# A change to a kernel

A Trainium2 kernel in raw Bass. Each change is traced through the code before it is run; then its result is given, and at the end why.

## The inputs

From the reference program:

~~~python
D_MODEL = 1024
BATCH = 1
SEQ = 256
DEPTH = 2
HEAD_DIM = 64
A_Q_HEADS = 8
A_KV_HEADS = 2
A_BLOCK = 128
WINDOW = 128
ROPE_THETA = 10000.0
B_HEADS = 8
GRID_W = 64
NA_MAX_KH = 8
NA_KW = 16
NA_QBLOCK_W = 16
NA_SPAN_W = 2 * NA_KW
A_Q_DIM = A_Q_HEADS * HEAD_DIM
A_KV_DIM = A_KV_HEADS * HEAD_DIM
B_DIM = B_HEADS * HEAD_DIM
ATTN_IN = A_Q_DIM + 2 * A_KV_DIM + 3 * B_DIM
ATTN_OUT = A_Q_DIM + B_DIM
SSM_D_INNER = 2 * D_MODEL
SSM_HEAD_DIM = 64
SSM_HEADS = SSM_D_INNER // SSM_HEAD_DIM
SSM_GROUPS = 8
SSM_STATE = 128
SSM_CONV = 5
SSM_CHUNK = 128
SSM_CONV_DIM = SSM_D_INNER + 2 * SSM_GROUPS * SSM_STATE
SSM_IN = SSM_D_INNER + SSM_CONV_DIM + 2 * SSM_HEADS
D_FF = 4 * D_MODEL
DN_ALPHA = (2 * DEPTH) ** 0.25
DN_BETA = (8 * DEPTH) ** -0.25
LN_EPS = 1e-5
RMS_EPS = 1e-5
NEG_INF = -1e30
N_ATTN_LAYERS = (DEPTH + 1) // 2
N_SSM_LAYERS = DEPTH // 2
EPS = 1e-6
BLOCK_Q = 128
RET_HEADS = 4
RET_DK = 64
RET_DV = 128
RET_CHUNK = 128
FOX_HEADS = 4
FOX_DH = 128
MLA_HEADS = 4
def setup_inputs(seed=0):
    out = dict(first_inputs(seed))
    for name, value in second_inputs(seed + 1).items():
        if name != "x":
            out[name + "_2"] = value
    return out
def setup_inputs(seed=0):
    import zlib
    import numpy as np
    out = dict(_drawn_inputs(seed))
    spreads = {}
    factors = {'attn_sink': 8.0,
     'attn_rpb': 5.934,
     'ssm_conv_b': 3.34,
     'ssm_D': 3.925,
     'mla_q_norm_g_2': 8.0,
     'mla_kv_norm_g_2': 5.379,
     'gate_b_2': 8.0,
     'router_grp_b_2': 5.941,
     'router_exp_b_2': 8.0}
    for name, (base, spread) in spreads.items():
        noise = np.random.default_rng([zlib.crc32(name.encode()), seed]).standard_normal(out[name].shape)
        drawn = base * np.exp(spread * noise) if base else spread * noise
        out[name] = __import__('jax').numpy.asarray(drawn.astype(out[name].dtype))
    for name, factor in factors.items():
        out[name] = (out[name] * factor).astype(out[name].dtype)
    return out
~~~

## The kernel

This version passes the check below. Parts that the changes do not touch are left out, as marked.

~~~python
from contextlib import ExitStack
import numpy as np
import concourse.bass as bass
from concourse import mybir
F32 = mybir.dt.float32
I32 = mybir.dt.int32
ALU = mybir.AluOpType
ACT = mybir.ActivationFunctionType
AX = mybir.AxisListType.X
P = 128
T = 256
D = 1024
# ... lines 13 to 26 left out
    def at(self, *key):
        if self.counting:
            return []
        return self.known[key]
class Counted:
    def then_inc(self, sem, n=1):
        return self
# ... lines 34 to 39 left out
class Engine:
# ... lines 41 to 43 left out
    def stage(self, name):
        self.sem = f"{self.name}_{name}"
    def wait_ge(self, *events):
        need = {}
        for ev in events:
            for sem, value in ev if isinstance(ev, list) else [ev] if ev else []:
                need[sem] = max(need.get(sem, 0), value)
        for sem, value in need.items():
            if self.past.get(sem, 0) < value:
                self.past[sem] = value
                self.e.wait_ge(self.sems[sem], value)
    def then_inc(self, ins, *keys):
        self.n[self.sem] = self.n.get(self.sem, 0) + 1
        ins.then_inc(self.sems[self.sem], 1)
        ev = (self.sem, self.n[self.sem])
        for key in keys:
            self.board.put(key if isinstance(key, tuple) else (key,), ev)
        return ev
# ... lines 62 to 68 left out
    def mm(self, o, lhsT, rhs, start, stop):
        return self.e.matmul(o, lhsT=lhsT, rhs=rhs, start=start, stop=stop, skip_group_check=True)
# ... lines 71 to 74 left out
    def ts(self, o, i, s1, s2, op0, op1=None):
# ... lines 76 to 80 left out
    def tt(self, o, a, b, op):
        return self.e.tensor_tensor(o, a, b, op)
    def cp(self, o, i):
        if self.name == "act":
            return self.e.copy(o, i)
        return self.e.tensor_copy(o, i)
# ... lines 87 to 90 left out
class Places:
# ... lines 92 to 98 left out
    def take(self, key, hold=False):
# ... lines 100 to 107 left out
    def drop(self, key):
        self.turn.append(self.home[key])
    def of(self, key):
        return self.bufs[self.home.get(key, 0)]
class Arena:
    def __init__(self, ap, size):
        self.ap, self.size, self.pos = ap, size, 0
    def get(self, *shape):
        n = 1
        for s in shape:
            n *= s
        a = self.ap[:, self.pos:self.pos + n]
        self.pos += n
        assert self.pos <= self.size, (self.pos, self.size)
        if len(shape) == 2:
            a = a.rearrange("p (a b) -> p a b", a=shape[0])
        if len(shape) == 3:
            a = a.rearrange("p (a b c) -> p a b c", a=shape[0], b=shape[1])
        return a
def build(nc, d, out, consts):
    with ExitStack() as ctx:
        board = Board()
        at = board.at
        def sb(name, shape, dt=F32):
            return ctx.enter_context(nc.sbuf_tensor(name, shape, dt))
        psb = [ctx.enter_context(nc.psum_tensor(f"ps{i}", [P, 512], F32))[:, :] for i in range(8)]
        banks = Places(psb)
# ... lines 135 to 137 left out
        XT = XTGB[:, 0:2048].rearrange("p (c t) -> p c t", c=8)
# ... lines 139 to 142 left out
        FIRST = ("maska", "ropec", "ropes")
# ... lines 144 to 147 left out
        ASZ = 32072
        TOP = ASZ - 3 * SLAB
        arena = Arena(sb("arena", [P, ASZ])[:, :], ASZ)
        arena.pos = ASZ - sum(consts[name] for name in FIRST)
        for name in FIRST:
            C[name] = arena.get(consts[name])
        BLOCK1 = ASZ - sum(consts[name] for name in FIRST)
# ... lines 155 to 159 left out
        for name in ("x0", "x1", "aq0", "aq1", "aq2", "aq3", "ident", "rope", "consts", "c", "pos", "gb", "sink", "maska", "ssmp", "late", "keep", "half0", "half1", "half2", "half3", "ada_b", "cols", "mod", "gate_b",
                     "fox_fb", "mla_g", "abias", "router_b", "rw", "srow", "se0", "se1", "se2", "out"):
            sems[name] = ctx.enter_context(nc.semaphore("s_" + name))
        for i in range(NRING + 6):
            sems[f"ring{i}"] = ctx.enter_context(nc.semaphore(f"s_ring{i}"))
        for e in ("pe", "act", "dve", "pool"):
            for st in STAGES:
                sems[f"{e}_{st}"] = ctx.enter_context(nc.semaphore(f"s_{e}_{st}"))
        for e in ("pe", "act", "pool"):
            for l in range(2):
                sems[f"{e}_gen{l}"] = ctx.enter_context(nc.semaphore(f"s_{e}_gen{l}"))
        for l in range(2):
            for j in range(3):
                sems[f"gen{l}_w{j}"] = ctx.enter_context(nc.semaphore(f"s_gen{l}_w{j}"))
            sems[f"gen{l}_x"] = ctx.enter_context(nc.semaphore(f"s_gen{l}_x"))
# ... lines 175 to 177 left out
        def load(sp, key, src, kc, n, hold=False):
            i, was = ring.take(key, hold)
            if was is not None:
                sp.wait_ge(at("free", was))
            shape[key] = (kc, n)
            sp.landed(sp.e.dma_start(ring.bufs[i][:, 0:kc * n], src), f"ring{i}", ("w", key))
        def slab(sp, key, name, off, kc, n, hold=False):
            load(sp, key, d[name][off:off + P * kc * n].rearrange("(p f) -> p f", p=P), kc, n, hold)
        def slabs_in_halves(sp, keys, name, offs, kc, n, by_chunk, sem):
            place = {}
            for h in range(2):
                for j, (key, off) in enumerate(zip(keys, offs)):
                    if h == 0:
                        place[key], was = ring.take(key)
                        if was is not None:
                            sp.wait_ge(at("free", was))
# ... lines 194 to 204 left out
        def load_behind_halves(sp, keys, name, offs, kc, n):
            place = {}
            for h in range(2):
                for key, off in zip(keys, offs):
# ... lines 209 to 212 left out
                    sp.wait_ge(at("free" if h else "free half", was))
# ... lines 214 to 216 left out
        def weights(key):
            kc, n = shape[key]
            return ring.of(key)[:, 0:kc * n].rearrange("p (c n) -> p c n", c=kc)
        def bank(pe, *key, hold=False):
            i, was = banks.take(key, hold)
            if was is not None:
                pe.wait_ge(at("read", *was))
            return psb[i]
        def ps_of(*key):
            return banks.of(key)
        def bcast(src):
            return src.partition_broadcast(P)
        def gemm_t1(pe, key, s, n, t, ready=None, kcs=8, xt=XT, mid=None):
            w = weights(s)
# ... lines 231 to 238 left out
            pe.then_inc(ins, (*key, t), *([("free", s)] if t else []))
# ... lines 240 to 242 left out
        def gemm_f(pe, key, s, nf, kcs=8, xt=XT, also=None, mid=None):
            w = weights(s)
            for f in range(0, nf, 2):
# ... lines 246 to 253 left out
                pe.then_inc(ins, (*key, f // 2), *([("free", s)] if f == nf - 2 else []))
# ... lines 255 to 265 left out
        def turned(e, key, t, dst, n, done):
            for c0 in range(0, n, 4):
                m = min(4, n - c0)
                e.wait_ge(at(*key, t, c0))
                ins = e.cp(dst[:, c0:c0 + m, t * P:(t + 1) * P],
                           ps_of(*key, t, c0)[:, 0:m * P].rearrange("p (a b) -> p a b", a=m))
                e.then_inc(ins, ("read", *key, t, c0), *([done] if c0 + m == n else []))
# ... lines 273 to 313 left out
        def norm_v(v, n, t, k):
# ... lines 315 to 322 left out
            return v.then_inc(v.ts(X[:, t, :], X[:, t, :], lmv[:, t, 0:1], lrs[:, t:t + 1], ALU.subtract, ALU.mult),
# ... lines 324 to 336 left out
        def rstd(pool, o, before, *done):
            pool.wait_ge(before, at("half"))
            return pool.then_inc(pool.tt(o, o, C["half"][:, 0:o.shape[-1]], ALU.pow), *done)
# ... lines 340 to 343 left out
        def rope(v, ps, nh, ctab, stab, outs, tmp, reads, done):
# ... lines 345 to 348 left out
            s1 = stab[:, 0:32].unsqueeze(1).to_broadcast([P, nh, 32])
            s2 = stab[:, 32:64].unsqueeze(1).to_broadcast([P, nh, 32])
            v.then_inc(v.tt(a, ps, cb, ALU.mult), *reads)
            v.then_inc(v.tt(b[:, :, 0:32], ps[:, :, 32:64], s1, ALU.mult), *reads)
            k = v.then_inc(v.tt(b[:, :, 32:64], ps[:, :, 0:32], s2, ALU.mult), *reads)
            v.wait_ge(k)
            for o in outs:
                k = v.then_inc(v.tt(o, a, b, ALU.add), *done)
# ... lines 357 to 360 left out
        def in_pool(pool):
# ... lines 362 to 372 left out
            pool.landed(pool.e.dma_start(posi, d["positions"]), "pos", "pos")
            next_gb(pool, "ln1_g", "ln1_b", 0, 0, "ln1")
            for i in range(3):
                for j, name in enumerate(("_g", "_b")):
                    pool.landed(pool.e.dma_start(lncol[:, i, j, :], d[("ln1", "ln2")[i % 2] + name][i // 2:i // 2 + 1, :]
                                                 .rearrange("a (q c) -> (a q) c", c=8)), "cols", "lncol")
            for l in range(2):
                for j, name in enumerate(("norm1_g", "norm2_g")):
# ... lines 381 to 392 left out
        def x_half_turned(e, t, c0):
            e.wait_ge(at("xt", 0, t, c0))
            ins = e.cp(XT[:, c0:c0 + 4, t * P:(t + 1) * P], ps_of("xt", 0, t, c0).rearrange("p (a b) -> p a b", a=4))
# ... lines 396 to 401 left out
        arena.pos = 0
        qT, kT = arena.get(4, T), arena.get(2, T)
        qbT, kbT = arena.get(4, T), arena.get(4, T)
        vA, vB = arena.get(2, P), arena.get(2, 512)
# ... lines 406 to 408 left out
        rot_tmp = arena.get(1024)
        a_s = [arena.get(512) for _ in range(4)]
        a_p = [arena.get(512) for _ in range(4)]
# ... lines 412 to 420 stand in the diff
            shape["aq"] = (8, 512)
            src = d["attn_w_in"][0:P * SLAB].rearrange("(p f) -> p f", p=P)
            for j in range(4):
                f = slice(j * 1024, (j + 1) * 1024)
                if j == 3:
                    sp.landed(sp.e.dma_start(X[:, 1, :], d["x"][P:T, :]), "x1", ("x0", 1))
                sp.landed(sp.e.dma_start(ring.bufs[i][:, f], src[:, f]), f"aq{j}", ("aq w", j))
            slab(sp, "akv", "attn_w_in", P * 4096, 8, 256)
            for j in range(3):
                slab(sp, f"ab{j}", "attn_w_in", P * (6144 + 4096 * j), 8, 512)
            sp.landed(sp.e.dma_start(abias, d["attn_bias"].rearrange("(p h f) -> p h f", p=P, h=8)), "abias", "abias")
            slab(sp, "ao0", "attn_w_out", 0, 4, 1024)
# ... lines 433 to 438 stand in the diff
        def attn_pe(pe):
            pe.stage("attn")
            w = weights("aq")
            for t in range(2):
# ... lines 443 to 447 left out
                    ins = pe.mm(ps, XT[:, c, t * P:(t + 1) * P], w[:, c, :], c == 0, c == 7)
                pe.then_inc(ins, ("aq", t), *([("free", "aq")] if t else []))
            gemm_t(pe, ("akv",), "akv", 256)
# ... lines 451 to 467 stand in the diff
                pe.wait_ge(at("w", "ao0"), *[at("aOT", c) for c in range(4)])
                for c in range(4):
                    ins = pe.mm(ps, OT[:, c, q // 2 * P:(q // 2 + 1) * P], w[:, c, q % 2 * 512:(q % 2 + 1) * 512],
                                c == 0, False)
                pe.then_inc(ins, ("ao a", q), *([("free", "ao0")] if q == 3 else []))
            def out_b(q, cs, before_2=None):
                w = weights("ao1")
                pe.wait_ge(at("w", "ao1"))
                t, n = q // 2, q % 2
                for c in cs:
                    if c == 2 and before_2:
                        before_2()
                    pe.wait_ge(at("aOT", 4 + c))
                    ins = pe.mm(ps_of("ao", q), OT[:, 4 + c, t * P:(t + 1) * P], w[:, c, n * 512:(n + 1) * 512],
                                False, c == 3)
                if cs[-1] == 3 and n == 1:
                    pe.then_inc(ins, ("ao", t), *([("free", "ao1")] if t else []))
            def scores(i):
                if i < 4:
                    qa, ka = qT[:, i, :], kT[:, i // 2, :]
# ... lines 488 to 494 stand in the diff
                        p0 = slice(64 * j, 64 * j + 64)
                        ins = pe.mm(ps[j][:, t * T:(t + 1) * T], qa[p0, t * P:(t + 1) * P], ka[p0, :], True, True)
                        if t:
                            pe.then_inc(ins, ("as", 2 * i + j))
            def turn_p(h):
                p_ = a_p[h % 4]
                ps = bank(pe, "at", h)
                pe.wait_ge(at("ap", h))
                for (t, kc, c0) in AB:
                    ins = pe.e.transpose(ps[:, kc * T + t * P:kc * T + (t + 1) * P], p_[:, c0:c0 + P], C["ident"])
# ... lines 505 to 511 stand in the diff
                        if i < 4:
                            va = vA[:, :, 64 * (h // 4):64 * (h // 4) + 64]
                        else:
                            va = vB[:, :, 64 * (h - 8):64 * (h - 8) + 64]
                        pe.wait_ge(at("apt", h))
                        ins = pe.mm(ps[64 * j:64 * j + 64, 0:T], va[:, kc, :], a_pt[h % 4][:, kc * T:(kc + 1) * T],
                                    kc == 0, kc == 1)
# ... lines 519 to 528 stand in the diff
                if i:
                    apply(i - 1)
# ... lines 531 to 539 stand in the diff
            out_b(3, (0, 1, 2, 3), lambda: turn_rows(pe, 1, 0, X, at("x", 1, 0)))
            for q in range(4):
                banks.drop(("ao", q))
        def attn_act(act):
            act.stage("attn")
            act.wait_ge(at("c"))
            act.then_inc(act.act(csil, small[:, 44:52], ACT.Silu), "csil")
            for t in range(2):
                act.wait_ge(at("akv", t), at("ak rope read", t))
# ... lines 549 to 562 stand in the diff
                if h >= 4:
                    act.wait_ge(at("at", h - 4))
                for t in range(2):
                    act.then_inc(act.act(p_[:, t * T:(t + 1) * T], s[:, t * T:(t + 1) * T], ACT.Exp,
# ... lines 567 to 570 left out
            def copy_pt(h):
# ... lines 572 to 574 left out
                act.then_inc(act.cp(a_pt[h % 4], ps_of("at", h)), ("apt", h), ("read", "at", h))
            def heads_out(i):
                act.wait_ge(at("av", i))
# ... lines 578 to 585 stand in the diff
                between(BETWEEN[i][0])
                if i:
                    heads_out(i - 1)
                between(BETWEEN[i][1])
# ... lines 590 to 594 left out
        def attn_dve(v):
# ... lines 596 to 600 left out
            k = None
            for t in range(2):
                v.wait_ge(at("aq", t), k)
# ... lines 604 to 609 stand in the diff
                k = rope(v, ps_of("akv", t)[:, 0:128].rearrange("p (h x) -> p h x", h=2), 2,
                         C["ropec"][:, t * 64:t * 64 + 64], C["ropes"][:, t * 64:t * 64 + 64],
                         [kv[:, :, 0, :], kv[:, :, 1, :]], rot_tmp, [("ak rope read", t)], [("ak rope", t)])
# ... lines 613 to 643 left out
                                    ALU.mult), ("ap", h))
            for i in range(AP):
                for h in (2 * i, 2 * i + 1):
# ... lines 647 to 652 stand in the diff
                k = add_rows(v, ("ao",), t)
                norm_v(v, 1, t, k)
                norm_turned(v, 1, t)
# ... lines 656 to 661 left out
        def ada_piece(v, l, s, acc):
            w = weights(("ada", l, s))
# ... lines 664 to 668 left out
            for c in range(1, 8):
                v.wait_ge(k)
                k = v.then_inc(v.stt(m_, w[:, c, :], csil[:, c:c + 1], m_, ALU.mult, ALU.add),
                               *([("ada", l, s), ("free", ("ada", l, s))] if c == 7 else []))
        def ada_dve(v, l, n, acc, ab):
            for s in PIECES[l][n]:
                ada_piece(v, l, s, acc)
            if n == 7:
                v.wait_ge(at("ada mm", l, 2), at("ada_b", l))
                for j in range(4):
                    o = slice(32 * j, 32 * j + 3)
                    v.then_inc(v.tt(modc[l][o, :], ps_of("ada", l)[o, :], ab[o, :], ALU.add), ("modc", l),
                               ("read", "ada", l))
        def ada_pe(pe, l, n, acc):
            for r in range(3):
                if n < 2 or 4 * r + 3 not in PIECES[l][n - 2]:
                    continue
                ps = bank(pe, "ada", l, hold=True) if r == 0 else ps_of("ada", l)
# ... lines 687 to 690 left out
                if r == 2:
                    banks.drop(("ada", l))
        def ada_b_pool(pool, l, ab):
            rows = d["ada_b"][12 * l:12 * l + 12, :].rearrange("(r j) n -> j r n", j=4)
            for j in range(4):
                pool.landed(pool.e.dma_start(ab[32 * j:32 * j + 3, :], rows[j]), "ada_b", ("ada_b", l))
# ... lines 697 to 701 left out
        def blocks_b(l, s):
            w = weights(("m2", l, s))
# ... lines 704 to 723 left out
        def mlp_pe(pe, l, n, hT, h0, acc, turn_0, sA, sB):
# ... lines 725 to 735 left out
            def plain(ps, q, start, mid=None):
                w = weights(("m2", l, NS))
# ... lines 738 to 745 left out
            for s in range(NS):
                a11, a12, a21, a22 = blocks_a(hT, s)
                b11, b12, b21, b22 = blocks_b(l, s)
                s1, s2, s3, s4_ = sA[s % 2]
                t1, t2, t3, t4 = sB
                pairs = {1: (a11, b11), 2: (a12, b21), 3: (s4_, b22), 4: (a22, t4), 5: (s1, t1), 6: (s2, t2), 7: (s3, t3)}
                last = s == NS - 1
                pe.wait_ge(at("w", ("m2", l, s)), at("h", l, s))
                for k in ORDER[last]:
                    ps = ps_of("P", l, k) if s else bank(pe, "P", l, k, hold=True)
                    a, b = pairs[k]
# ... lines 757 to 762 left out
                    pe.then_inc(ins, ("P done", l, s, k), *([("free", ("m2", l, s))] if k == 3 else []),
# ... lines 764 to 766 left out
            ps = bank(pe, "mo", l, hold=True)
            for k in ORDER[1]:
                banks.drop(("P", l, k))
            if l == 0:
                turn_0()
            pe.then_inc(plain(ps, 3, True, turn_0 if l else None), ("free", ("m2", l, NS)), ("mo", l))
            banks.drop(("mo", l))
        def mlp_act(act, l, hT, h0, sU):
# ... lines 775 to 790 left out
            act.then_inc(act.cp(sU, ps_of("P", l, 1)), ("P1", l), ("read", "P", l, 1))
        def block_sums(v, l, s, hT, sA, sB):
            a11, a12, a21, a22 = blocks_a(hT, s)
            b11, b12, b21, b22 = blocks_b(l, s)
            s1, s2, s3, s4_ = sA[s % 2]
# ... lines 796 to 799 left out
            if s >= 2:
                v.wait_ge(at("P done", l, s - 2, 6))
            k = v.then_inc(v.tt(s1, a21, a22, ALU.add), ("S", l, s))
            v.wait_ge(k)
            k = v.then_inc(v.tt(s2, s1, a11, ALU.subtract), ("S", l, s))
            v.then_inc(v.tt(s3, a11, a21, ALU.subtract), ("S", l, s))
            v.wait_ge(k)
            v.then_inc(v.tt(s4_, a12, s2, ALU.subtract), ("S", l, s))
            v.wait_ge(at("w", ("m2", l, s)), at("P done", l, s - 1, 5) if s else at("ada mm", l, 2))
            k1 = v.then_inc(v.tt(t1, b12, b11, ALU.subtract), ("T", l, s, 5))
            if s:
                v.wait_ge(at("P done", l, s - 1, 7))
            v.then_inc(v.tt(t3, b22, b12, ALU.subtract), ("T", l, s, 7))
            v.wait_ge(k1, at("P done", l, s - 1, 6) if s else None)
            k2 = v.then_inc(v.tt(t2, b22, t1, ALU.subtract), ("T", l, s, 6))
            v.wait_ge(k2, at("P done", l, s - 1, 4) if s else None)
            v.then_inc(v.tt(t4, b21, t2, ALU.subtract), ("T", l, s, 4), ("free", ("m2", l, s)))
# ... lines 817 to 843 left out
        def mlp_dve(v, l, hT, acc, ab, sA, sB):
            for s in range(8):
                if s == 7:
                    ada_dve(v, l, s, acc, ab)
# ... lines 848 to 852 left out
                if s < 7:
                    if l and s == 1:
                        gain_dve(v, 0)
                    ada_dve(v, l, s, acc, ab)
# ... lines 857 to 863 left out
        arena.pos = 0
        hT0 = arena.get(32, T)
        acc_at = arena.pos
        acc0 = [arena.get(512) for _ in range(8)]
        ab_at = arena.pos
        ab0, modc[0] = arena.get(512), arena.get(512)
        h0_at = arena.pos
# ... lines 871 to 918 left out
        arena.pos = 0
# ... lines 920 to 927 left out
        s_pos = arena.pos
        s_u = [arena.get(2, 260) for _ in range(2)]
        s_v = [arena.get(2, T) for _ in range(2)]
        s_tok = arena.get(2, 512)
        CONV = [2, 3, 0, 1] + list(range(4, 16))
        arena.pos = s_pos
        s_cb = [arena.get(768) for _ in range(2)]
        s_E = [arena.get(2, 768) for _ in range(3)]
        assert arena.pos <= BLOCK1
# ... lines 937 to 980 left out
        def z_chunk(pe, f):
# ... lines 982 to 987 left out
            pe.then_inc(ins, ("z", f), *([("free", s)] if f % 4 == 3 else []))
        def so_part(pe, s, q):
# ... lines 990 to 996 left out
            if q == 3:
                pe.then_inc(ins, ("free", ("so", s)), *([("so", 1)] if s == 3 else []))
            elif s == 3 and q == 1:
                pe.then_inc(ins, ("so", 0))
        def ssm_pe(pe):
# ... lines 1002 to 1052 left out
            def apply(i):
# ... lines 1054 to 1062 left out
                pe.then_inc(ins, ("sy", i), *([("free", "scan")] if i == SP - 1 else []))
# ... lines 1064 to 1091 left out
        def ssm_act(act):
            act.stage("ssm")
            act.wait_ge(at("u0"), at("ssmp"))
            for t in range(2):
                act.wait_ge(at("st", t))
                act.then_inc(act.cp(s_tok[:, t, :], ps_of("st", t)), "s tok", ("read", "st", t))
# ... lines 1098 to 1101 left out
            for n, i in enumerate(CONV):
# ... lines 1103 to 1107 left out
                k = act.then_inc(act.cp(u[:, :, 2:258], two(ps_of("sw", s, fp))), ("read", "sw", s, fp))
# ... lines 1109 to 1120 left out
                if n == 8:
                    act.wait_ge(at("arow mm"))
                    act.then_inc(act.cp(arow[0:32, :], ps_of("arow")[0:32, 0:T]), "arow", ("read", "arow"))
# ... lines 1124 to 1127 left out
            def z_out(f):
                act.wait_ge(at("z", f))
                return act.then_inc(act.cp(zT[:, f, :], ps_of("z", f)[:, 0:T]), ("read", "z", f))
# ... lines 1131 to 1166 left out
        def ssm_dve(v):
# ... lines 1168 to 1193 left out
            for n, i in enumerate(CONV):
# ... lines 1195 to 1202 left out
                if n == 8:
# ... lines 1204 to 1206 left out
                    k = v.then_inc(v.cp(bcol, ps[:, :, 1, :]), "cols", ("read", "acol"))
                    v.wait_ge(k, at("cols"), at("arow mm"))
                    v.then_inc(v.tt(scol, bcol, ncol, ALU.subtract), "scol")
# ... lines 1210 to 1240 left out
            def norm_a(g):
                z2, x2 = zT[:, 2 * g:2 * g + 2, :], xcT[:, 2 * g:2 * g + 2, :]
                v.wait_ge(at("y", 2 * g), at("y", 2 * g + 1), at("z silu", g // 2))
                v.then_inc(v.tt(z2, x2, z2, ALU.mult), ("yz", g))
# ... lines 1245 to 1275 left out
        arena.pos = 0
# ... lines 1277 to 1285 left out
        arena.pos = xbase + 12 * T
# ... lines 1287 to 1356 left out
        def mlp1_dve(v):
            v.stage("mlp1")
            v.wait_ge(at("XT", 3, 1), at("pos"), at("consts"))
            k = v.then_inc(v.cp(posf, posi))
# ... lines 1361 to 1367 left out
            k = v.then_inc(v.ts(rB, rB, MAGIC, None, ALU.subtract))
# ... lines 1369 to 1386 left out
            v.then_inc(v.cp(cv[:, :, 32:64], cv[:, :, 0:32]), "rope2")
# ... lines 1388 to 1394 left out
        arena.pos = xbase
# ... lines 1396 to 1408 left out
        arena.pos = after_misc
# ... lines 1410 to 1426 left out
        arena.pos = after_misc
# ... lines 1428 to 1434 left out
        arena.pos = keep
        m_bufs = att_bufs()
        arena.pos = max(att_end, arena.pos)
# ... lines 1438 to 1442 left out
        arena.pos = work
# ... lines 1444 to 1470 left out
        def x_sums(v, l, nn):
            v.wait_ge(at("XT", nn, 0), at("XT", nn, 1))
            k = v.then_inc(v.tt(bT[1], XT[:, 0:4, P:T], XT[:, 0:4, 0:P], ALU.subtract), ("bT", l))
            v.then_inc(v.tt(bT[3], XT[:, 4:8, P:T], XT[:, 0:4, P:T], ALU.subtract), ("bT", l))
            v.wait_ge(k)
            k = v.then_inc(v.tt(bT[2], XT[:, 4:8, P:T], bT[1], ALU.subtract), ("bT", l))
            v.wait_ge(k)
            v.then_inc(v.tt(bT[4], XT[:, 4:7, 0:P], bT[2][:, 0:3, :], ALU.subtract), ("bT", l))
            v.then_inc(v.tt(bT4, XT[:, 7, 0:P], bT[2][:, 3, :], ALU.subtract), ("bT", l))
        def slab_sums(v, l, k, part):
            w = weights(block_slab(l, k))
            S = bS[k % 2]
            if part == 0:
# ... lines 1484 to 1486 left out
                v.then_inc(v.tt(S[2], S[1], w[:, 0:4, 0:T], ALU.subtract), ("bS", l, k, 2))
            elif part == 1:
                v.wait_ge(at("bS", l, k, 1))
                v.then_inc(v.tt(w[:, 0:4, T:2 * T], w[:, 0:4, 0:T], w[:, 0:4, T:2 * T], ALU.subtract), ("bS", l, k, 3))
            else:
                v.wait_ge(at("bS", l, k, 2), at("bp", l, k - 1, 2) if k else None)
                v.then_inc(v.tt(bS4, w[:, 4:8, 0:T], S[2], ALU.subtract), ("bS", l, k, 4))
# ... lines 1494 to 1506 left out
        def slab_products(pe, l, k, r):
# ... lines 1508 to 1522 left out
            pe.then_inc(ins, ("bp", l, k, r), *([("free", slab_)] if r == 3 else []))
# ... lines 1524 to 1529 left out
        def slab_results(v, l, k, r):
            c11, c12, c21, c22 = block_parts(l, k)
            done = block_done(l, k)
            def plus(o, n, x):
                if BLOCKS[k][0] == "fq":
                    return v.stt(o, product(l, k, r, n), FS, x, ALU.mult, ALU.add)
                return v.tt(o, product(l, k, r, n), x, ALU.add)
            v.wait_ge(at("bp", l, k, r))
            if k < 2:
                if r == 1:
                    v.wait_ge(at("P1", l, k))
                    e = v.then_inc(plus(c12, 0, c11), ("U2", l, k), ("read", "bp", l, k, 1))
                    v.wait_ge(e)
                    v.then_inc(v.tt(c11, product(l, k, 0, 1), c11, ALU.add), done, ("read", "bp", l, k, 0))
                elif r == 2:
                    v.wait_ge(at("U2", l, k))
                    e = v.then_inc(plus(c21, 0, c12), ("U3", l, k), ("read", "bp", l, k, 2))
                    f = v.then_inc(v.tt(c12, product(l, k, 1, 1), c12, ALU.add), ("U4", l, k), ("read", "bp", l, k, 1))
                    v.wait_ge(e)
                    v.then_inc(v.tt(c22, product(l, k, 1, 1), c21, ALU.add), done, ("read", "bp", l, k, 1))
                    v.wait_ge(f)
                    v.then_inc(plus(c12, 1, c12), done, ("read", "bp", l, k, 2))
                else:
                    v.wait_ge(at("U3", l, k))
                    v.then_inc(plus(c21, 0, c21), done, ("read", "bp", l, k, 3))
                return
            if r == 0:
                v.wait_ge(at("P1", l, k))
                v.then_inc(plus(c12, 1, c11), ("U2", l, k), ("read", "bp", l, k, r))
            elif r == 1:
                v.wait_ge(at("U2", l, k))
                e = v.then_inc(plus(c21, 1, c12), ("read", "bp", l, k, r))
                v.then_inc(plus(c12, 0, c12), ("U4", l, k), ("read", "bp", l, k, r))
                v.wait_ge(e)
                v.then_inc(plus(c22, 0, c21), ("U3", l, k), ("read", "bp", l, k, r))
            elif r == 2:
                v.wait_ge(at("U3", l, k), at("U4", l, k))
                v.then_inc(plus(c12, 0, c12), done, ("read", "bp", l, k, r))
                v.then_inc(plus(c21, 1, c21), done, ("read", "bp", l, k, r))
            else:
                v.then_inc(plus(c11, 0, c11), done, ("read", "bp", l, k, r))
# ... lines 1571 to 1595 left out
        def causal_pe(pe, l, br, h, what, v_, bufs):
            sc, pr, pt, st = bufs
            k = (br, l)
            if what == "turn":
                ps = bank(pe, "ct", *k, h)
                pe.wait_ge(at("cp", *k, h))
# ... lines 1602 to 1610 left out
        def causal_act(act, l, br, h, what, bufs):
# ... lines 1612 to 1620 left out
            elif what == "turn":
# ... lines 1622 to 1625 left out
                act.then_inc(act.cp(pt[h % 2][:, 0:T], ps[:, 0:T]), ("cpt", *k, h), ("read", "ct", *k, h))
                act.then_inc(act.cp(pt[h % 2][:, T + P:], ps[:, T + P:]), ("cpt", *k, h), ("read", "ct", *k, h))
            elif h % 2 == 0:
                act.wait_ge(at("cv", *k, h))
                act.then_inc(act.cp(yT[br][:, h, :], ps_of("cv", *k, h)[:, 0:T]), ("yT", l, br), ("read", "cv", *k, h),
                                *([("free", ("attention", l))] if br == 2 else []))
        def causal_dve(v, l, br, h, what, bufs):
# ... lines 1633 to 1654 left out
            elif h % 2 == 1:
                v.wait_ge(at("cv", *k_, h))
                v.then_inc(v.cp(yT[br][:, h, :], ps_of("cv", *k_, h)[:, 0:T]), ("yT", l, br), ("read", "cv", *k_, h),
                              *([("free", ("attention", l))] if br == 2 else []))
        def mix_pe(pe, l, nn):
# ... lines 1660 to 1739 left out
            for t in range(2):
# ... lines 1741 to 1744 left out
                pe.then_inc(ins, ("qp", l, t), *([("free", ("wq", l))] if t else []))
# ... lines 1746 to 1754 left out
            for t in range(2):
# ... lines 1756 to 1758 left out
                pe.then_inc(ins, ("vm", l, t), *([("free", ("wkv", l))] if t else []))
# ... lines 1760 to 1794 left out
            def router(t, n):
# ... lines 1796 to 1799 left out
                if n:
                    pe.then_inc(ins, ("rt", l, t), *([("free", ("router", l))] if t else []))
                    banks.drop(("rt", l, t))
            def out(t, n, **between):
# ... lines 1804 to 1810 left out
                pe.then_inc(ins, ("ob", l, t, n), *([("free", ("ow", l, n))] if t else []))
# ... lines 1812 to 1826 left out
        def mix_act(act, l, nn):
# ... lines 1828 to 1839 left out
            act.then_inc(act.cp(misc[:, 0, :], ps_of("misc", l, 0)[:, 0:452]), ("misc ready", l), ("read", "misc", l, 0))
# ... lines 1841 to 1884 left out
            act.then_inc(act.cp(knT[:, 0:2, :], two(ps_of("kn", l, 0))), ("mla ready", l), ("read", "kn", l, 0))
            act.wait_ge(at("vm", l, 0))
            act.then_inc(act.cp(vM[:, 0, :], ps_of("vm", l, 0)), ("v", 2, l), ("read", "vm", l, 0))
# ... lines 1888 to 1911 left out
        def mix_dve(v, l, nn):
# ... lines 1913 to 1933 left out
            v.then_inc(v.cp(misc[:, 1, :], ps_of("misc", l, 1)[:, 0:452]), ("misc ready", l), ("read", "misc", l, 1))
# ... lines 1935 to 1994 left out
            lfk = v.then_inc(v.stt(lf, lf, 0.0, lt_, ALU.min, ALU.subtract))
# ... lines 1996 to 2035 left out
            for t in range(2):
                v.wait_ge(at("qp", l, t), k)
# ... lines 2038 to 2041 left out
                k = v.then_inc(v.ts(qpt[:, t, :], qpt[:, t, :], MS, None, ALU.mult), ("qp rope", l, t))
            v.wait_ge(at("kn", l, 2))
            v.then_inc(v.cp(knT[:, 2:4, :], two(ps_of("kn", l, 2))), ("mla ready", l), ("read", "kn", l, 2))
            v.wait_ge(at("vm", l, 1))
            v.then_inc(v.cp(vM[:, 1, :], ps_of("vm", l, 1)), ("v", 2, l), ("read", "vm", l, 1))
# ... lines 2047 to 2072 left out
            for br in range(3):
                for fp in range(4):
# ... lines 2075 to 2085 left out
                    v.then_inc(v.tt(m_, m_, t_, ALU.add), *([("mg", l, fp), ("free", ("extra", l))] if br == 2 else []))
# ... lines 2087 to 2130 left out
        arena.pos = xbase + 2 * SLAB
# ... lines 2132 to 2152 left out
        arena.pos = x_h_at
# ... lines 2154 to 2206 left out
        def general_act(act, l):
# ... lines 2208 to 2213 left out
            for e in range(NE):
                for fp in range(2):
# ... lines 2216 to 2221 left out
                    act.then_inc(act.cp(g_u, two(psb[2 * fp + 1])), ("gen silu", l, e, fp))
                act.wait_ge(at("gen w2 read", l, e))
                for t in range(2):
                    for n in range(2):
                        if e:
                            act.wait_ge(at("gen sum", l, e - 1, t))
                        act.then_inc(act.cp(g_y[:, t, n * 512:(n + 1) * 512], psb[4 + 2 * t + n]), ("gen y", l, e, t, n))
# ... lines 2229 to 2290 left out
        def moe_pool(pool, l, nn):
# ... lines 2292 to 2296 left out
            else:
                pool.wait_ge(at("free", last_over_gate[l]))
# ... lines 2299 to 2301 left out
        def moe_pe(pe, l, nn):
# ... lines 2303 to 2345 left out
            def inner(i, nm):
# ... lines 2347 to 2349 left out
                for c in range(8):
# ... lines 2351 to 2356 left out
                    if c == 3 and i == 0:
                        pe.then_inc(ins, ("free half", (nm, l, i, 0)), ("free half", (nm, l, i, 1)))
                pe.then_inc(ins, (nm, l, i), ("free", (nm, l, i, 0)), ("free", (nm, l, i, 1)))
# ... lines 2360 to 2365 left out
            def outer(i):
# ... lines 2367 to 2369 left out
                def part(f, n):
# ... lines 2371 to 2374 left out
                if i < NP - 1:
# ... lines 2376 to 2378 left out
                    pe.then_inc(ins, ("xy", l, i, 0), ("xy", l, i, 1), ("free", ("exp_w2", l, i, 0)),
                                ("free", ("exp_w2", l, i, 1)))
                else:
                    for n in range(2):
# ... lines 2383 to 2388 left out
                        pe.then_inc(ins, ("xy", l, i, n), *([("free", ("exp_w2", l, i, j)) for j in range(2)] if n else []))
# ... lines 2390 to 2472 left out
        def moe_act(act, l, nn):
# ... lines 2474 to 2483 left out
            def group_rows(g):
                for n in range(2):
# ... lines 2486 to 2488 left out
                    act.then_inc(act.cp(xr[:, n * 512:(n + 1) * 512], ps_of("xr", l, g, n)), ("xr ready", l, g, n),
# ... lines 2490 to 2494 left out
            for i in range(NP):
# ... lines 2496 to 2505 left out
                act.then_inc(act.cp(x_ht, ps_of("xht", l, i).rearrange("p (a b) -> p a b", a=4)),
# ... lines 2507 to 2518 left out
        def moe_dve(v, l, nn):
# ... lines 2520 to 2522 left out
            def best(x, n, many, mask, k, *done):
# ... lines 2524 to 2533 left out
                return v.then_inc(v.ts(mask, mask, many - 0.5, None, ALU.is_lt), *done)
# ... lines 2535 to 2551 left out
            def group_cols(g, name):
                v.wait_ge(at(name, l, g))
                k = {"gc": slice(0, 1), "gw": slice(1, 2), "gcw": slice(0, 2)}[name]
                v.then_inc(v.cp(cs[:, k, :], ps_of(name, l, g)[:, 0:16].rearrange("p (k e) -> p k e", k=2)[:, k, :]),
                           *([("gc in", l, g)] if name != "gw" else []), *([("gw in", l, g)] if name != "gc" else []),
                           ("read", name, l, g))
            def group_turned(g):
# ... lines 2559 to 2561 left out
                v.then_inc(v.cp(pgt, ps_of("pgt", l, g)[:, 0:T]), ("pgt ready", l, g), ("read", "pgt", l, g))
# ... lines 2563 to 2590 left out
            def weights_turned(i):
                v.wait_ge(at("pwt", l, i))
                if i in ptok:
                    if i == NP - 1:
                        v.wait_ge(at("xc", l, i - 2, 1))
                    v.then_inc(v.cp(ptok[i], ps_of("pw", l, i)[:, 0:T]), ("pwt ready", l, i), ("read", "pw", l, i))
# ... lines 2597 to 2795 left out
        def _(eng):
            sync_program(eng)
        @block.tensor
        def _(eng):
            tensor_program(eng)
        @block.scalar
        def _(eng):
            scalar_program(eng)
        @block.vector
        def _(eng):
            vector_program(eng)
        @block.gpsimd
        def _(eng):
# ... lines 2809 to 2934 left out
~~~

## The check

Each version is built for the chip and then run in the instruction-level simulator with its race detector on. The run must end, and the outputs must be finite and agree with the reference within bounds. A version can fail by a data race, a semaphore race, a deadlock, NaN or inf, wrong values, a read of memory that it has not written, or a refusal by the build. The simulator fills memory that was never written with NaN and refuses most reads of bytes that still belong to an earlier tile.

## Change 1, to the kernel above

~~~diff
--- before.py
+++ after.py
@@ -412,9 +412,87 @@
         a_pt = [arena.get(512) for _ in range(4)]
         a_st = [arena.get(16) for _ in range(4)]
         abias = arena.get(8, 512)
+        qX = [arena.get(4, P) for _ in range(4)]
+        qS = [[arena.get(4, T) for _ in range(2)] for _ in range(2)]
+        qS4 = arena.get(4, T)
+        assert arena.pos <= BLOCK1
         AH, AP = 16, 8
-        BETWEEN = [((0,), (4,)), ((1,), (5,)), ((8,), ()), ((9,), ()), ((2,), (6,)), ((3,), (7,)), ((10,), (11,)),
-                   ((12,), (13,))]
+        BETWEEN = [((0,), (1,)), ((2,), (3,)), ((4,), (5,)), ((6,), (7, 8)), ((9,), (10,)), ((12,), (11,)),
+                   ((13,), (14,)), ((15,), (16,))]
+        AB_GROUPS = ((1, 2), (6, 5), (7, 3), (4,))
+        def ab_x_sums(v):
+            x1, x2, x3, x4 = qX
+            v.wait_ge(at("XT", 0, 0), at("XT", 0, 1))
+            k = v.then_inc(v.tt(x1, XT[:, 0:4, P:T], XT[:, 0:4, 0:P], ALU.subtract), "abX")
+            v.then_inc(v.tt(x3, XT[:, 4:8, P:T], XT[:, 0:4, P:T], ALU.subtract), "abX")
+            v.wait_ge(k)
+            k = v.then_inc(v.tt(x2, XT[:, 4:8, P:T], x1, ALU.subtract), "abX")
+            v.wait_ge(k)
+            v.then_inc(v.tt(x4, XT[:, 4:8, 0:P], x2, ALU.subtract), "abX")
+        def ab_sums(e, k):
+            w = weights(f"ab{k}")
+            s1, s2 = qS[k % 2]
+            e.wait_ge(at("w", f"ab{k}"), at("abp", k - 2, 1) if k >= 2 else None)
+            i1 = e.then_inc(e.tt(s1, w[:, 0:4, T:2 * T], w[:, 4:8, T:2 * T], ALU.add), ("abS", k, 5))
+            e.wait_ge(i1)
+            i2 = e.then_inc(e.tt(s2, s1, w[:, 0:4, 0:T], ALU.subtract), ("abS", k, 6))
+            e.then_inc(e.tt(w[:, 0:4, T:2 * T], w[:, 0:4, 0:T], w[:, 0:4, T:2 * T], ALU.subtract), ("abS", k, 7))
+            e.wait_ge(i2, at("abp", k - 1, 2) if k else None)
+            e.then_inc(e.tt(qS4, w[:, 4:8, 0:T], s2, ALU.subtract), ("abS", k, 3))
+        def ab_product(k, r, n):
+            ps = ps_of("abp", k, r)[:, n * T:(n + 1) * T]
+            return ps if k == 2 else ps.rearrange("p (f t) -> p f t", f=2)
+        def ab_parts(k):
+            if k == 2:
+                return vB[:, 0, 0:T], vB[:, 1, 0:T], vB[:, 0, T:2 * T], vB[:, 1, T:2 * T]
+            g = (qbT, kbT)[k]
+            return g[:, 0:2, 0:P], g[:, 0:2, P:T], g[:, 2:4, 0:P], g[:, 2:4, P:T]
+        def ab_products(pe, k, r):
+            w = weights(f"ab{k}")
+            s1, s2 = qS[k % 2]
+            x1, x2, x3, x4 = qX
+            pairs = {1: (XT[:, 0:4, 0:P], w[:, 0:4, 0:T]), 2: (XT[:, 4:8, 0:P], w[:, 4:8, 0:T]), 3: (XT[:, 4:8, P:T], qS4),
+                     4: (x4, w[:, 4:8, T:2 * T]), 5: (x1, s1), 6: (x2, s2), 7: (x3, w[:, 0:4, T:2 * T])}
+            ps = bank(pe, "abp", k, r, hold=r == 0)
+            pe.wait_ge(at("w", f"ab{k}"), at("abX"))
+            for n, p in enumerate(AB_GROUPS[r]):
+                x, y = pairs[p]
+                if p in (3, 5, 6, 7):
+                    pe.wait_ge(at("abS", k, p))
+                for f in range(1 if k == 2 else 2):
+                    for c in range(4):
+                        if k == 2:
+                            ins = pe.mm(ps[:, n * T:(n + 1) * T], x[:, c, :], y[:, c, :], c == 0, c == 3)
+                        else:
+                            ins = pe.mm(ps[:, n * T + f * P:n * T + (f + 1) * P], y[:, c, f * P:(f + 1) * P], x[:, c, :],
+                                        c == 0, c == 3)
+            pe.then_inc(ins, ("abp", k, r), *([("free", f"ab{k}")] if r == 3 else []))
+            if r == 1:
+                banks.drop(("abp", k, 0))
+        def ab_first(act, k):
+            act.wait_ge(at("abp", k, 0))
+            act.then_inc(act.cp(ab_parts(k)[0], ab_product(k, 0, 0)), ("abP1", k), ("read", "abp", k, 0))
+        def ab_results(v, k, r):
+            c11, c12, c21, c22 = ab_parts(k)
+            def plus(o, q, n, x, *done):
+                return v.then_inc(v.tt(o, ab_product(k, q, n), x, ALU.add), ("read", "abp", k, q), *done)
+            v.wait_ge(at("abp", k, r))
+            if r == 1:
+                v.wait_ge(at("abP1", k))
+                e = plus(c12, 1, 0, c11, ("abU2", k))
+                v.wait_ge(e)
+                plus(c11, 0, 1, c11, ("ablow", k))
+            elif r == 2:
+                v.wait_ge(at("abU2", k))
+                e = plus(c21, 2, 0, c12, ("abU3", k))
+                f = plus(c12, 1, 1, c12)
+                v.wait_ge(e)
+                plus(c22, 1, 1, c21, ("abhigh", k))
+                v.wait_ge(f)
+                plus(c12, 2, 1, c12, ("ablow", k))
+            else:
+                v.wait_ge(at("abU3", k))
+                plus(c21, 3, 0, c21, ("abhigh", k))
         AB = [(t, kc, t * T + kc * P) for kc in range(2) for t in range(2)]
         def attn_sp(sp):
             i, _ = ring.take("aq")
@@ -433,6 +511,8 @@
             slab(sp, "ao1", "attn_w_out", P * SLAB, 4, 1024)
         def attn_pool(pool):
             pool.stage("attn")
+            for k in range(3):
+                ab_sums(pool, k)
             for t in range(2):
                 rstd(pool, lrs[:, t:t + 1], at("var", 1, t), ("rstd", 1, t))
             next_gb(pool, "ln2_g", "ln2_b", 0, 0, "ln2", at("x gb", 1, 1))
@@ -451,17 +531,6 @@
             for t in range(2):
                 turn(pe, ("aqT",), t, lambda c: qtok[:, t, c * P:(c + 1) * P], 4, at("aq rope", t))
                 turn(pe, ("akT",), t, lambda c: kdup[:, t, c * P:(c + 1) * P], 2, at("ak rope", t))
-            def proj(j):
-                s = f"ab{j // 4}"
-                w = weights(s)
-                ps = bank(pe, "ab", j)
-                pe.wait_ge(at("w", s))
-                for c in range(8):
-                    if j < 8:
-                        ins = pe.mm(ps[:, 0:T], w[:, c, (j % 4) * P:(j % 4 + 1) * P], XT[:, c, :], c == 0, c == 7)
-                    else:
-                        ins = pe.mm(ps, XT[:, c, (j - 8) * P:(j - 7) * P], w[:, c, :], c == 0, c == 7)
-                pe.then_inc(ins, ("ab", j), *([("free", s)] if j in (3, 7, 9) else []))
             def out_a(q):
                 w = weights("ao0")
                 ps = bank(pe, "ao", q, hold=True)
@@ -488,7 +557,8 @@
                     pe.wait_ge(at("aqT"), at("akT"))
                 else:
                     qa, ka = qbT[:, i - 4, :], kbT[:, i - 4, :]
-                    pe.wait_ge(at("abT", i - 4), at("abT", i))
+                    part = "ablow" if i < 6 else "abhigh"
+                    pe.wait_ge(at(part, 0), at(part, 1))
                 ps = [bank(pe, "as", 2 * i + j) for j in range(2)]
                 for t in range(2):
                     for j in range(2):
@@ -505,7 +575,7 @@
                 pe.then_inc(ins, ("at", h))
             def apply(i):
                 ps = bank(pe, "av", i)
-                pe.wait_ge(at("avA" if i < 4 else "avB"))
+                pe.wait_ge(at("avA") if i < 4 else at("ablow" if i < 6 else "abhigh", 2))
                 for kc in range(2):
                     for j in range(2):
                         h = 2 * i + j
@@ -519,10 +589,12 @@
                 pe.then_inc(ins, ("av", i))
             def between(what):
                 for j in what:
-                    if j < 10:
-                        proj(j)
+                    if j < 12:
+                        ab_products(pe, j // 4, j % 4)
+                    elif j < 16:
+                        out_a(j - 12)
                     else:
-                        out_a(j - 10)
+                        out_b(0, (0, 1))
             for i in range(AP):
                 scores(i)
                 between(BETWEEN[i][0])
@@ -531,9 +603,10 @@
                 between(BETWEEN[i][1])
                 turn_p(2 * i)
                 turn_p(2 * i + 1)
-            out_b(0, (0, 1, 2))
+            out_b(0, (2,))
+            out_b(1, (0, 1))
             apply(AP - 1)
-            out_b(1, (0, 1, 2))
+            out_b(1, (2,))
             out_b(0, (3,))
             out_b(1, (3,))
             out_b(2, (0, 1, 2, 3))
@@ -549,14 +622,6 @@
                 act.then_inc(act.cp(vA[:, t, :], ps_of("akv", t)[:, 128:256]), "avA", ("read", "akv", t))
             for t in range(2):
                 turned(act, ("aqT",), t, qT, 4, ("aqT",))
-            def proj(j):
-                ps = ps_of("ab", j)
-                act.wait_ge(at("ab", j))
-                if j < 8:
-                    ins = act.cp((qbT if j < 4 else kbT)[:, j % 4, :], ps[:, 0:T])
-                    act.then_inc(ins, ("abT", j), ("read", "ab", j))
-                else:
-                    act.then_inc(act.cp(vB[:, j - 8, :], ps), "avB", ("read", "ab", j))
             def exps(h):
                 s, p_, sm = a_s[h % 4], a_p[h % 4], a_st[h % 4]
                 act.wait_ge(at("amax", h))
@@ -578,8 +643,8 @@
                 act.then_inc(act.cp(OT[:, i, :], ps_of("av", i)[:, 0:T]), ("aOT", i), ("read", "av", i))
             def between(what):
                 for j in what:
-                    if j < 10:
-                        proj(j)
+                    if j < 12 and j % 4 == 0:
+                        ab_first(act, j // 4)
             for i in range(AP):
                 exps(2 * i)
                 exps(2 * i + 1)
@@ -604,6 +669,8 @@
                 k = rope(v, ps_of("aq", t).rearrange("p (h x) -> p h x", h=8), 8, C["ropec"][:, t * 64:t * 64 + 64],
                          C["ropes"][:, t * 64:t * 64 + 64], [qtok[:, t, :].rearrange("p (h x) -> p h x", h=8)],
                          rot_tmp, [("read", "aq", t)], [("aq rope", t)])
+                if t == 0:
+                    ab_x_sums(v)
             for t in range(2):
                 kv = kdup[:, t, :].rearrange("p (g c x) -> p g c x", g=2, c=2)
                 v.wait_ge(at("akv", t), k)
@@ -647,6 +714,9 @@
                     scores(h)
                 for h in (2 * i, 2 * i + 1):
                     normalise(h)
+                for j in BETWEEN[i][0] + BETWEEN[i][1]:
+                    if j < 12 and j % 4:
+                        ab_results(v, j // 4, j % 4)
             v.wait_ge(at("consts"))
             ada_piece(v, 0, 0, acc0)
             for t in range(2):
~~~

### Trace

1. Hunks in order.
- Hunk 1: new arena tiles `qX` (4 × [4,128]), `qS` (4 × [4,256]), `qS4`; a new assert; new `BETWEEN`; helpers for a seven-product block scheme, with keys `abX`, `abS`, `abp`, `abP1`, `abU2`, `abU3`, `ablow`, `abhigh`.
- Hunk 2: Pool runs `ab_sums` for k = 0, 1, 2 first in `attn_pool`.
- Hunk 3: PE `proj` is removed.
- Hunks 4 and 5: `scores` and `apply` wait on `ablow`/`abhigh`.
- Hunks 6 and 7: PE `between` is rerouted; the `out_b` chunks are split.
- Hunks 8 and 9: ACT `proj` is replaced by `ab_first`.
- Hunks 10 and 11: DVE gains `ab_x_sums` and `ab_results`.

2. Space. Visible words before: 1024+512+1024+1024+256+1024, then 1024+2048+2048+2048+64+4096, total 16192. New: 2048+4096+1024 = 7168, giving 23360. The tiles on lines 406 to 408 and the sizes behind `BLOCK1` are left out, so the total cannot be formed. `qtok`, `kdup` and `OT` by their indexing need about 1024+512+2048, near 26944 against `ASZ = 32072` less three constants. One aliasing question arises: `TOP = ASZ - 3 * SLAB` = 19784 with SLAB 4096 (the 8×512 slab `aq`), so the new tiles lie above it. The uses of `TOP` are left out. `acc0` starts at 8192, among the old tiles.

3. Algebra. With A = w transposed and B = XT, T = 256: A11 = `w[:,0:4,0:T]`, A12 = `w[:,4:8,0:T]`, A21 = `w[:,0:4,T:2T]`, A22 = `w[:,4:8,T:2T]`. Pool forms s1 = A21+A22, s2 = s1−A11, s3 = A11−A21 in place, `qS4` = A12−s2. DVE forms x1 = B12−B11, x2 = B22−x1, x3 = B22−B12, x4 = B21−x2. Products: P1 = A11B11, P2 = A12B21, P3 = qS4·B22, P4 = A22·x4, P5 = s1·x1, P6 = s2·x2, P7 = s3·x3. Results: c12 = P1+P6, c11 = P1+P2, c21 = c12+P7, c12 += P5, c22 = c21+P5, c12 += P3, c21 += P4. This is Winograd's form with the sign of P4 carried in x4. The bank halves agree with `AB_GROUPS`: `(1,0)`=P6, `(0,1)`=P2, `(2,0)`=P7, `(1,1)`=P5, `(2,1)`=P3, `(3,0)`=P4. For k = 2, `c12 = vB[:,1,0:T]` is tokens 128.., features 0..255, as the second token half requires.

4. Accumulation groups. Each four-matmul group closes (`c == 3`) before the next `start` in that bank. The Trainium skill, PSUM — Partial Sum Buffer, states that a first matmul clears bits, not data, and that matmuls complete in program order; finished sums survive. `out_b(0)` runs c = 0,1 then 2 then 3 in the held bank `("ao",0)` with no new start; `out_b(1)` likewise. Each chunk appears once.

5. Pool operands. All `ab_sums` operands are fp32 SBUF, legal for GpSimd. The read of s1 waits `i1`; the read of s2 waits `i2`. Does the in-place write of `w[:,0:4,T:2T]` overtake the read by `i1`? `e.wait_ge(i1)` precedes it. PE reads that block only as P7 after `("abS",k,7)`. P1, P2 and P4 read blocks that nobody rewrites.

6. Reuse of `qS` and `qS4`. For k = 2, `qS[0]` is rewritten after `("abp",0,1)`, the group holding P6 and P5. `qS4` for k waits `("abp",k-1,2)`, the group holding P3. Ring release: `("free","ab{k}")` is raised at r = 3. Pool's last read of w, `("abS",k,3)`, was awaited by PE at r = 2, so the release follows it.

7. PSUM readers. Bank `("abp",k,0)` is read by ACT, then by DVE after `at("abP1",k)`, so the two engines do not overlap. It is held until r = 1 is issued, then dropped; the next taker waits `("read","abp",k,0)`, posted by both engines. Bank `("abp",k,1)` is not held, yet DVE reads it again at r = 2. Can this deadlock? A retaker waits for DVE's r = 2 step, which needs PE's `("abp",k,2)`.
- k = 0: after j=1 (end of i=0) PE takes at0, at1, as2, as3, then j=2. Four takes fall between.
- k = 1: j=5 ends i=2; at4, at5, as6, as7, then j=6.
- k = 2: j=9 then `apply(3)`, then j=10.

DVE does r = 2 after `normalise` of that trip. For k = 0 the retake comes after at0, at1, as2, as3, abp02, av0, abp03, so at the earliest it is `at2`, if rotation is oldest first. `turn_p(2)` takes its bank and waits on the read; DVE's r = 2 needs only `normalise(2,3)` and `abp02`, both reachable. The body of `take` is left out. If a dropped bank is queued twice or early, bank abp00 was already read in trip 0.

8. Order of `ablow`/`abhigh`. `scores(4)` needs `ablow` for k = 0 (j=2, trip 1) and k = 1 (j=6, trip 3). `scores(6)` needs `abhigh` 1 (j=7, trip 3). `apply(4)` in trip 5 needs `ablow` 2 (j=10, trip 4). `apply(6)` in trip 7 needs `abhigh` 2 (j=11, trip 5). Each PE product precedes its consumer. ACT's `ab_first(1)` sits in trip 2 after `exps(4)`, `exps(5)`, and needs only PE's j=4. `out_a(0)` in trip 5 needs `aOT` 0..3; `apply(3)` ran in trip 4. `out_b(0,(0,1))` in trip 7 follows `apply(6)` and needs `aOT` 4, 5. With four `ao` banks held from trip 7, four banks rotate among as14, as15, av6, at14, at15, av7, each freed by readers that need no later PE work.

9. DVE hazards in `ab_results`. At r = 1, `c11` is overwritten after `wait_ge(e)`, which covers its read. At r = 2, `e = plus(c21,2,0,c12)` reads c12 and `f = plus(c12,1,1,c12)` overwrites c12 with no wait between. Is this a race? It is a write after a read on one engine. The Trainium skill, VectorE: DVE Perf Modes, names the same-engine read-after-write as unsafe; its PSUM page calls the DVE queue strict FIFO. The identical pair stands in `slab_results`, which shows the detector accepts it. At r = 3, c21 is overwritten after `c22` read it, the same class, in a later trip or step. Every read-after-write has a wait: `abU2`, `e`, `f`, `abU3`. Each instruction has one PSUM input.

10. `ab_x_sums`. It waits `("XT",0,0)` and `("XT",0,1)`; the lines posting them in `x_half_turned` are left out, and the key matches `x_sums`. It sits after the t = 0 rope, and XT half 1 needs no later DVE attention work that is printed. Reads of x1 and x2 wait on `k`. XT is rewritten at norm 1, after `("ao",t)`, which follows every product.

11. Removed waits. `abT` and `avB` lose both producers and consumers. The writes to `qbT`, `kbT`, `vB` are first writes, each covered by `ablow` or `abhigh`.

12. Weighing. No printed line yields a certain fault. The riskiest access is the late read of bank `("abp",k,1)`, closed by its `("read","abp",k,q)` post and by PE issuing r = 2 before the bank returns. Possible only through unseen lines: the `BLOCK1` assert, or an overlap above `TOP`. The forecast is a pass.

Verdict before the run: it passes the check (chance of passing: 70 in 100).

### Result

The version passed the check. It also gave the right result on a Trainium2 chip.

## Why change 1 passed

A near version deadlocked:

~~~text
DeadlockException: Deadlock detected!
simulate(): machine quiescent with 37 timeline(s) still parked — deadlock:
  core 0 I-1122: parked on SemWait { wait: SyncWait { sync_type: semaphore, id: 156, ant_name: Some("s_act_attn"), wait_mode: sem_ge_imm, wait_value: Some(15), wait_reg: None }, receive_overhead_ns: 29 }
  core 0 I-13402: parked on SemWait { wait: SyncWait { sync_type: semaphore, id: 150, ant_name: Some("s_pe_mix0"), wait_mode: sem_ge_imm, wait_value: Some(73), wait_reg: None }, receive_overhead_ns: 8 }
[cut]
~~~

From that version to this one (the hunks that bear on the fault; 2 others are left out):

~~~diff
--- before.py
+++ after.py
@@ -424,22 +424,22 @@
             x1, x2, x3, x4 = qX
             v.wait_ge(at("XT", 0, 0), at("XT", 0, 1))
-            k = v.then_inc(v.tt(x1, XT[:, 0:4, P:T], XT[:, 0:4, 0:P], ALU.subtract), "qX")
-            v.then_inc(v.tt(x3, XT[:, 4:8, P:T], XT[:, 0:4, P:T], ALU.subtract), "qX")
-            v.wait_ge(k)
-            k = v.then_inc(v.tt(x2, XT[:, 4:8, P:T], x1, ALU.subtract), "qX")
-            v.wait_ge(k)
-            v.then_inc(v.tt(x4, XT[:, 4:8, 0:P], x2, ALU.subtract), "qX")
+            k = v.then_inc(v.tt(x1, XT[:, 0:4, P:T], XT[:, 0:4, 0:P], ALU.subtract), "abX")
+            v.then_inc(v.tt(x3, XT[:, 4:8, P:T], XT[:, 0:4, P:T], ALU.subtract), "abX")
+            v.wait_ge(k)
+            k = v.then_inc(v.tt(x2, XT[:, 4:8, P:T], x1, ALU.subtract), "abX")
+            v.wait_ge(k)
+            v.then_inc(v.tt(x4, XT[:, 4:8, 0:P], x2, ALU.subtract), "abX")
         def ab_sums(e, k):
             w = weights(f"ab{k}")
             s1, s2 = qS[k % 2]
-            e.wait_ge(at("w", f"ab{k}"), at("qp", k - 2, 1) if k >= 2 else None)
-            i1 = e.then_inc(e.tt(s1, w[:, 0:4, T:2 * T], w[:, 4:8, T:2 * T], ALU.add), ("qS", k, 5))
+            e.wait_ge(at("w", f"ab{k}"), at("abp", k - 2, 1) if k >= 2 else None)
+            i1 = e.then_inc(e.tt(s1, w[:, 0:4, T:2 * T], w[:, 4:8, T:2 * T], ALU.add), ("abS", k, 5))
             e.wait_ge(i1)
-            i2 = e.then_inc(e.tt(s2, s1, w[:, 0:4, 0:T], ALU.subtract), ("qS", k, 6))
-            e.then_inc(e.tt(w[:, 0:4, T:2 * T], w[:, 0:4, 0:T], w[:, 0:4, T:2 * T], ALU.subtract), ("qS", k, 7))
-            e.wait_ge(i2, at("qp", k - 1, 2) if k else None)
-            e.then_inc(e.tt(qS4, w[:, 4:8, 0:T], s2, ALU.subtract), ("qS", k, 3))
+            i2 = e.then_inc(e.tt(s2, s1, w[:, 0:4, 0:T], ALU.subtract), ("abS", k, 6))
+            e.then_inc(e.tt(w[:, 0:4, T:2 * T], w[:, 0:4, 0:T], w[:, 0:4, T:2 * T], ALU.subtract), ("abS", k, 7))
+            e.wait_ge(i2, at("abp", k - 1, 2) if k else None)
+            e.then_inc(e.tt(qS4, w[:, 4:8, 0:T], s2, ALU.subtract), ("abS", k, 3))
         def ab_product(k, r, n):
-            ps = ps_of("qp", k, r)[:, n * T:(n + 1) * T]
+            ps = ps_of("abp", k, r)[:, n * T:(n + 1) * T]
             return ps if k == 2 else ps.rearrange("p (f t) -> p f t", f=2)
         def ab_parts(k):
@@ -454,10 +454,10 @@
             pairs = {1: (XT[:, 0:4, 0:P], w[:, 0:4, 0:T]), 2: (XT[:, 4:8, 0:P], w[:, 4:8, 0:T]), 3: (XT[:, 4:8, P:T], qS4),
                      4: (x4, w[:, 4:8, T:2 * T]), 5: (x1, s1), 6: (x2, s2), 7: (x3, w[:, 0:4, T:2 * T])}
-            ps = bank(pe, "qp", k, r, hold=r == 0)
-            pe.wait_ge(at("w", f"ab{k}"), at("qX"))
+            ps = bank(pe, "abp", k, r, hold=r == 0)
+            pe.wait_ge(at("w", f"ab{k}"), at("abX"))
             for n, p in enumerate(AB_GROUPS[r]):
                 x, y = pairs[p]
                 if p in (3, 5, 6, 7):
-                    pe.wait_ge(at("qS", k, p))
+                    pe.wait_ge(at("abS", k, p))
                 for f in range(1 if k == 2 else 2):
                     for c in range(4):
@@ -467,31 +467,31 @@
                             ins = pe.mm(ps[:, n * T + f * P:n * T + (f + 1) * P], y[:, c, f * P:(f + 1) * P], x[:, c, :],
                                         c == 0, c == 3)
-            pe.then_inc(ins, ("qp", k, r), *([("free", f"ab{k}")] if r == 3 else []))
+            pe.then_inc(ins, ("abp", k, r), *([("free", f"ab{k}")] if r == 3 else []))
             if r == 1:
-                banks.drop(("qp", k, 0))
+                banks.drop(("abp", k, 0))
         def ab_first(act, k):
-            act.wait_ge(at("qp", k, 0))
-            act.then_inc(act.cp(ab_parts(k)[0], ab_product(k, 0, 0)), ("qP1", k), ("read", "qp", k, 0))
+            act.wait_ge(at("abp", k, 0))
+            act.then_inc(act.cp(ab_parts(k)[0], ab_product(k, 0, 0)), ("abP1", k), ("read", "abp", k, 0))
         def ab_results(v, k, r):
             c11, c12, c21, c22 = ab_parts(k)
             def plus(o, q, n, x, *done):
-                return v.then_inc(v.tt(o, ab_product(k, q, n), x, ALU.add), ("read", "qp", k, q), *done)
-            v.wait_ge(at("qp", k, r))
+                return v.then_inc(v.tt(o, ab_product(k, q, n), x, ALU.add), ("read", "abp", k, q), *done)
+            v.wait_ge(at("abp", k, r))
             if r == 1:
-                v.wait_ge(at("qP1", k))
-                e = plus(c12, 1, 0, c11, ("qU2", k))
+                v.wait_ge(at("abP1", k))
+                e = plus(c12, 1, 0, c11, ("abU2", k))
                 v.wait_ge(e)
-                plus(c11, 0, 1, c11, ("qlow", k))
+                plus(c11, 0, 1, c11, ("ablow", k))
             elif r == 2:
-                v.wait_ge(at("qU2", k))
-                e = plus(c21, 2, 0, c12, ("qU3", k))
+                v.wait_ge(at("abU2", k))
+                e = plus(c21, 2, 0, c12, ("abU3", k))
                 f = plus(c12, 1, 1, c12)
                 v.wait_ge(e)
-                plus(c22, 1, 1, c21, ("qhigh", k))
+                plus(c22, 1, 1, c21, ("abhigh", k))
                 v.wait_ge(f)
-                plus(c12, 2, 1, c12, ("qlow", k))
+                plus(c12, 2, 1, c12, ("ablow", k))
             else:
-                v.wait_ge(at("qU3", k))
-                plus(c21, 3, 0, c21, ("qhigh", k))
+                v.wait_ge(at("abU3", k))
+                plus(c21, 3, 0, c21, ("abhigh", k))
         AB = [(t, kc, t * T + kc * P) for kc in range(2) for t in range(2)]
         def attn_sp(sp):
~~~

The change holds because its event keys are new. All stages share one `board`, so a key stands for the same posts throughout the kernel; this rule comes from the code and the message. The body of `board.put` is left out.

The near version named the products `("qp", k, r)`. `mix_pe` already posts `pe.then_inc(ins, ("qp", l, t), ...)`, so four keys collide: (0,0), (0,1), (1,0) and (1,1). A wait on `at("qp", 0, 0)` in `ab_first`, or on `at("qp", 0, 1)` in `ab_results` and `ab_sums`, then also carries an increment of the later mix stage.

The message fits this: I-13402 is parked on `s_pe_mix0` reaching 73, likely one of those attention waits. I-1122 is parked on `s_act_attn` reaching 15, likely PE waiting for ACT behind `ab_first`. PE issues the mix stage only after attention, so the cycle is closed. The semaphore waits are in the program itself, so a chip would hang too (not run).

In the passing kernel the `("qp", l, t)` line was safe because only the mix stage used that key. The line `pe.then_inc(ins, ("abp", k, r), ...)` and its matching waits keep it so. No printed line shows a collision for the other renamed keys, such as `qS` or `qlow`.

The trace in hindsight. No single step decided it: steps 3 to 9 closed algebra, reuse and ordering. Step 1 listed the new keys, but no step tested them against existing keys, the risk the near version shows.

Step 7 is false under its own oldest-first assumption: "at the earliest it is `at2`". The held bank leaves the turn and rejoins behind, so six takes lie ahead (at0, at1, as2, as3, abp02, av0), and `("abp",0,3)` retakes the bank. The r = 2 product is still issued first. Step 11 is false in calling the writes to `qbT`, `kbT` and `vB` first writes: `ab_results` writes `c11`, `c12` and `c21` again after their first write, and it is the last write of each block that posts `ablow` or `abhigh`.

Steps 2, 7 and 10 rested on left-out lines; step 9 leaned on `slab_results`. The result settles the `BLOCK1` assert, the `TOP` overlap and the `c12` pair.

To carry over. When a change adds named events to a kernel whose stages share one event board, search the whole kernel for each new key at the same tuple length. A key that a later stage also posts makes an early wait depend on work issued after it.
